# A change to a kernel

A Trainium2 kernel in Tile. Each change is traced through the code before it is run; then its result is given, and at the end why.

## The inputs

From the reference program:

~~~python
D_MODEL = 1024
BATCH = 1
SEQ = 512
DEPTH = 2
MEM_TOKENS = 256
N_BRANCH = 4
BRANCH_DIM = 512
CONV_DIM = 512
CONV_WIDTH = 3
DSA_HEADS = 8
DSA_HEAD_DIM = 64
IDX_HEADS = 8
IDX_DIM = 64
TOPK_MAX = 256
Q_BLOCK = 128
HG_HEADS = 4
HG_DK = 128
HG_DV = 128
HG_CHUNK = 64
MEM_HEADS = 4
MEM_HEAD_DIM = 128
ROPE_THETA = 500000.0
ROT_DIM = DSA_HEAD_DIM // 4
FFN_DIM = ((8 * D_MODEL // 3 + 255) // 256) * 256
EPS = 1e-6
SPLIT_SIZES = (CONV_DIM, CONV_DIM, CONV_DIM,
               DSA_HEADS * DSA_HEAD_DIM, DSA_HEAD_DIM, DSA_HEAD_DIM,
               IDX_HEADS * IDX_DIM, IDX_DIM, IDX_HEADS,
               HG_HEADS * HG_DK, HG_HEADS * HG_DK, HG_HEADS * HG_DV, HG_HEADS * HG_DV,
               MEM_HEADS * MEM_HEAD_DIM,
               N_BRANCH * D_MODEL)
IN_COLS = sum(SPLIT_SIZES)
kernel_name = 'hybrid_gated_conv_dsa_hgrn2_mem'
_drawn_inputs = setup_inputs
def setup_inputs(seed: int = 0) -> dict:
    key = jax.random.key(seed)
    ks = jax.random.split(key, 20)
    f32 = jnp.float32
    def nrm(k, shape, scale):
        return jax.random.normal(k, shape, f32) * scale
    def gain(k, shape):
        return 1.0 + 0.02 * jax.random.normal(k, shape, f32)
    return {
        'x': nrm(ks[0], (BATCH, SEQ, D_MODEL), 1.0),
        'mem': nrm(ks[1], (BATCH, MEM_TOKENS, D_MODEL), 1.0),
        'positions': jnp.broadcast_to(jnp.arange(SEQ, dtype=jnp.int32), (BATCH, SEQ)),
        'norm_mix': gain(ks[2], (DEPTH, D_MODEL)),
        'w_in': nrm(ks[3], (DEPTH, D_MODEL, IN_COLS), D_MODEL ** -0.5),
        'conv_w': nrm(ks[4], (DEPTH, CONV_WIDTH, CONV_DIM), CONV_WIDTH ** -0.5),
        'dsa_q_norm': gain(ks[5], (DEPTH, DSA_HEAD_DIM)),
        'dsa_k_norm': gain(ks[6], (DEPTH, DSA_HEAD_DIM)),
        'hgrn_lower_bounds': nrm(ks[7], (DEPTH, HG_HEADS * HG_DK), 0.5),
        'hgrn_out_norm': gain(ks[8], (DEPTH, HG_DV)),
        'mem_norm': gain(ks[9], (D_MODEL,)),
        'mem_w_kv': nrm(ks[10], (DEPTH, D_MODEL, 2 * MEM_HEADS * MEM_HEAD_DIM), D_MODEL ** -0.5),
        'mem_q_norm': gain(ks[11], (DEPTH, MEM_HEAD_DIM)),
        'mem_k_norm': gain(ks[12], (DEPTH, MEM_HEAD_DIM)),
        'w_lift': nrm(ks[13], (DEPTH, N_BRANCH, BRANCH_DIM, D_MODEL), BRANCH_DIM ** -0.5),
        'w_out': nrm(ks[14], (DEPTH, D_MODEL, D_MODEL), D_MODEL ** -0.5),
        'norm_ffn': gain(ks[15], (DEPTH, D_MODEL)),
        'ffn_w_up': nrm(ks[16], (DEPTH, D_MODEL, 2 * FFN_DIM), D_MODEL ** -0.5),
        'ffn_w_down': nrm(ks[17], (DEPTH, FFN_DIM, D_MODEL), FFN_DIM ** -0.5),
    }
def setup_inputs(seed=0):
    import zlib
    import numpy as np
    out = dict(_drawn_inputs(seed))
    spreads = {}
    factors = {'dsa_q_norm': 8.0,
     'dsa_k_norm': 8.0,
     'hgrn_lower_bounds': 4.192,
     'hgrn_out_norm': 5.98,
     'mem_norm': 8.0,
     'mem_q_norm': 8.0,
     'mem_k_norm': 8.0,
     'norm_ffn': 2.704}
    for name, (base, spread) in spreads.items():
        noise = np.random.default_rng([zlib.crc32(name.encode()), seed]).standard_normal(out[name].shape)
        drawn = base * np.exp(spread * noise) if base else spread * noise
        out[name] = __import__('jax').numpy.asarray(drawn.astype(out[name].dtype))
    for name, factor in factors.items():
        out[name] = (out[name] * factor).astype(out[name].dtype)
    return out
~~~

## The kernel

This version passes the check below. Parts that the changes do not touch are left out, as marked.

~~~python
import math
from contextlib import ExitStack
from itertools import chain
import numpy as np
import concourse.bass as bass
import concourse.tile as tile
from concourse import mybir
from concourse.masks import make_identity
from concourse._compat import with_exitstack
F32 = mybir.dt.float32
F32R = mybir.dt.float32r
I32 = mybir.dt.int32
U8 = mybir.dt.uint8
AF = mybir.ActivationFunctionType
OP = mybir.AluOpType
AX = mybir.AxisListType
PSUM = bass.MemoryType.PSUM
P = 128
S = 512
NT = S // P
D = 1024
KD = D // P
DEPTH = 2
MEM = 256
HD = 64
ROT = 16
# ... lines 27 to 31 left out
ROPE_THETA = 500000.0
C_AX, C_AB, C_AC, C_DQ, C_DK, C_IQ, C_IK = 0, 512, 1024, 1536, 2048, 2176, 2688
C_GQ, C_GF, C_GI, C_GG, C_MQ, C_GATE = 2760, 3272, 3784, 4296, 4808, 5320
REPL = -3.0e38
NONC = -2.0e38
OFF = -1.0e30
AHEAD = 3000
EARLY = ["mmbcmmbmmbsccsmmcsssmsccbmb", "mmbmmbmmcbsccsmmcsssmsccbmb"]
MM_BUFS = 3
TR_BUFS = 3
# ... lines 42 to 48 stand in the diff
SPACER = 48
R1, R2 = 6, 3
def pieces(value, bits, count):
    out, rest = [], value
    for _ in range(count):
        e = math.floor(math.log2(rest))
        q = 2.0 ** (e - bits + 1)
        c = math.floor(rest / q) * q
        out.append(c)
        rest -= c
    return out + [float(np.float32(rest))]
@with_exitstack
def hybrid_trunk(ctx: ExitStack, tc: tile.TileContext, x, mem, positions, norm_mix, w_in, conv_w,
                 dsa_q_norm, dsa_k_norm, hgrn_lower_bounds, hgrn_out_norm, mem_norm, mem_w_kv,
                 mem_q_norm, mem_k_norm, w_lift, w_out, norm_ffn, ffn_w_up, ffn_w_down, out):
    nc = tc.nc
    act, dve, pe, pool = nc.scalar, nc.vector, nc.tensor, nc.gpsimd
    consts = ctx.enter_context(tc.tile_pool(name="consts", bufs=1))
    start = ctx.enter_context(ExitStack())
    state = ctx.enter_context(tc.tile_pool(name="state", bufs=1))
    wpool = ctx.enter_context(tc.tile_pool(name="weights", bufs=2))
    psx = ctx.enter_context(ExitStack())
    bank = {}
    def mixer_banks():
# ... lines 73 to 75 left out
        bank.update(mm=lambda: pm.tile([P, 512], F32, name="mm"),
                    at=lambda: pa.tile([P, 512], F32, name="at", bufs=AT_BUFS),
                    tr=lambda: pa.tile([P, 512], F32, name="tr", bufs=TR_BUFS))
    def ffn_banks():
# ... lines 80 to 82 left out
        turn = [0]
        def down():
            turn[0] ^= 1
            return pc.tile([P, 512], F32, name="AB"[turn[0]])
# ... lines 87 to 89 left out
    sp = start.enter_context(tc.tile_pool(name="start", bufs=1))
# ... lines 91 to 94 left out
    def A(dst, src, func, **kw):
        names = tables.get(func, ())
        name = table["set"] if table["set"] in names else next(iter(names), None)
        if name is not None and name != table["set"]:
            load = act.preload_act_table_set(name)
            for u in table["users"]:
                tc.add_manual_dep(load.ins, u.name, order, reason="table set")
            table.update(set=name, load=load.ins, users=[])
        i = act.activation(dst, src, func, **kw)
        if name is not None:
            tc.add_manual_dep(i.ins, table["load"].name, order, reason="table set")
            table["users"].append(i.ins)
        return i
    def mm_ps():
        return bank["mm"]()
    def at_ps():
        return bank["at"]()
    def tr_ps():
        return bank["tr"]()
    def f(ap):
        return ap.bitcast(F32)
    consts.tile([P, SPACER], F32, name="spacer")
    ident = consts.tile([P, P], F32, name="ident")
    make_identity(nc, ident)
    ones_d = consts.tile([P, P], F32, name="ones_d")
    dve.memset(ones_d, 1.0 / D)
    ones_h = consts.tile([P, P], F32, name="ones_h")
    dve.memset(ones_h, 1.0 / P)
    eps = consts.tile([P, 1], F32, name="eps")
    dve.memset(eps, EPS)
    half = consts.tile([P, 1], F32, name="half")
    dve.memset(half, -math.log(2.0))
    one = consts.tile([P, 1], F32, name="one")
    dve.memset(one, 1.0)
    neg = consts.tile([P, P], F32, name="neg")
    dve.memset(neg, NONC)
    causal_bias = consts.tile([P, P], F32, name="causal_bias")
    dve.memset(causal_bias, 0.0)
    pool.affine_select(causal_bias, causal_bias, pattern=[[-1, P]], compare_op=OP.is_ge, fill=OFF,
                       base=0, channel_multiplier=1)
    future = consts.tile([P, P], U8, name="future")
    dve.tensor_scalar(future, causal_bias, 0.0, None, op0=OP.is_lt)
    tri_f = sp.tile([P, P], F32, name="tri_f")
    dve.memset(tri_f, 1.0)
    pool.affine_select(tri_f, tri_f, pattern=[[1, P]], compare_op=OP.is_ge, fill=0.0, base=0,
                       channel_multiplier=-1)
    tri = consts.tile([P, P], U8, name="tri")
    dve.tensor_copy(tri, tri_f)
# ... lines 143 to 169 stand in the diff
    def g_mix(l, c):
        return prm[:, l * KD + c:l * KD + c + 1]
# ... lines 172 to 180 stand in the diff
    gq_b, gk_b = [], []
    for l in range(DEPTH):
        a = sp.tile([P, HD], F32, name=f"gq_raw{l}")
        nc.gpsimd.dma_start(a, bass.AP(tensor=dsa_q_norm.tensor, offset=dsa_q_norm.offset + l * HD,
                                       ap=[[0, P], [1, HD]]))
        g = consts.tile([P, HD], F32, name=f"gq{l}")
        dve.tensor_scalar(g, a, HD ** -0.5, None, op0=OP.mult)
        gq_b.append(g)
        b = consts.tile([P, HD], F32, name=f"gk{l}")
# ... lines 190 to 192 left out
    def rstd(dst, ms, y, a):
        A(y, ms, AF.Ln, bias=eps[:, 0:1])
        A(y, y, AF.Exp, scale=-0.5, bias=half[:, 0:1])
        A(a, y, AF.Square, scale=2.0)
        dve.scalar_tensor_tensor(a, ms, EPS, a, op0=OP.add, op1=OP.mult)
        dve.scalar_tensor_tensor(dst, a, 3.0, y, op0=OP.subtract, op1=OP.mult, reverse0=True)
    def rstd_into(dst, ms, scratch, n):
        rstd(dst, ms, scratch(n), scratch(n))
    def small(n, name="small", bufs=12):
        return consts.tile([P, 8], F32, name=name, bufs=bufs)[:, :n]
    def sigmoid(dst, z, e):
        A(e, z, AF.Abs)
        A(e, e, AF.Exp, scale=-1.0)
        A(e, e, AF.Ln, bias=one[:, 0:1])
        dve.scalar_tensor_tensor(e, z, 0.0, e, op0=OP.min, op1=OP.subtract)
        A(dst, e, AF.Exp)
    class Chunk:
# ... lines 210 to 217 stand in the diff
                e = min(kt, k + self.step)
                m = (e - k) * n
                hi, lo = (wpool.tile([P, 1024], F32R, name=nm, bufs=W_BUFS)[:, :m].rearrange("p (k n) -> p k n", n=n)
                          for nm in ("w_hi", "w_lo"))
                with tc.high_priority(offset=AHEAD):
                    behind(A(hi, raw[:, k:e], AF.Copy), "mt" if "w" in first else "mt3" if k else "prm")
                    dve.tensor_sub(lo, raw[:, k:e], f(hi))
                self.parts.append((range(k, e), hi, lo))
            first["w"] = True
        def at(self, k):
            hi, lo = self.parts[k // self.step][1:]
            return hi[:, k % self.step, :], lo[:, k % self.step, :]
        def tile(self, k, j):
            hi, lo = self.at(k)
            return hi[:, j * P:(j + 1) * P], lo[:, j * P:(j + 1) * P]
    def wchunk(src, kt, n):
        return Chunk(src, kt, n)
    def pair(a, k, s=slice(None)):
        return a[0][:, k, s], a[1][:, k, s]
    def features(w, a, js, k0=0, kt=None, pss=None):
        kt = w.kt if kt is None else kt
        pss = [mm_ps() for _ in js] if pss is None else pss
        for ks, _, _ in w.parts:
            for j, ps in zip(js, pss):
                for k in ks:
                    mm3(ps, w.tile(k, j), pair(a, k0 + k), k0 + k == 0, k0 + k == kt - 1)
        return pss
    def tokens(w, a, t, ps, k0=0, kt=None):
        kt = w.kt if kt is None else kt
        for k in range(k0, k0 + w.kt):
            mm3(ps, pair(a, k, slice(t * P, (t + 1) * P)), w.at(k - k0), k == 0, k == kt - 1)
    def mm3(ps, a, b, first, last, go_on=False):
        ah, al = a
        bh, bl = b
        pe.matmul(ps, ah, bh, start=first, stop=False, skip_group_check=go_on)
        pe.matmul(ps, ah, bl, start=False, stop=False, skip_group_check=go_on)
        pe.matmul(ps, al, bh, start=False, stop=last, skip_group_check=go_on)
    x_dram = nc.dram_tensor("x_spill", [P, KD, S], F32, kind="Internal").ap()
    kv_dram = [nc.dram_tensor(f"kv{l}", [P, 4, 2, 2, MEM], F32, kind="Internal").ap() for l in range(DEPTH)]
    def new_h():
        return (state.tile([P, KD, S], F32R, name="h_hi", bufs=1),
                state.tile([P, KD, S], F32R, name="h_lo", bufs=1))
    def h_chunk(h, ssq, c, gain, xs):
        A(h[0][:, c, :], xs, AF.Copy, scale=gain)
        dve.scalar_tensor_tensor(h[1][:, c, :], xs, gain, f(h[0][:, c, :]), op0=OP.mult, op1=OP.subtract)
# ... lines 263 to 275 left out
    def norm_feature(ssq):
        ps = tr_ps()
        pe.matmul(ps, ones_d, ssq, start=True, stop=True)
# ... lines 279 to 281 left out
    def norm_token(ssq):
        ps = tr_ps()
        for t in range(NT):
            pe.matmul(ps[:, t:t + 1], ssq[:, t * P:(t + 1) * P], ones_d[:, 0:1], start=True, stop=True)
# ... lines 286 to 288 left out
    def steps(*gens):
        gens = list(gens)
        while gens:
            for g in list(gens):
                if next(g, gens) is gens:
                    gens.remove(g)
    cos2 = consts.tile([P, NT, ROT], F32, name="cos2")
    sin2 = consts.tile([P, NT, ROT], F32, name="sin2")
    pos_i = sp.tile([NT, P], I32, name="pos_i")
    nc.gpsimd.dma_start(pos_i, positions.rearrange("b (c p) -> (b c) p", p=P))
    def rope_tables():
        rp = sp
        pos_f = rp.tile([NT, P], F32, name="pos_f")
        dve.tensor_copy(pos_f, pos_i)
        ps = tr_ps()
        pe.transpose(ps[:, :NT], pos_f, ident[:NT, :NT])
# ... lines 305 to 309 left out
        for j in range(ROT // 2):
            dve.tensor_scalar(r[:, :, j], pos, float(freq[j]), None, op0=OP.mult)
# ... lines 312 to 314 left out
        def nearest(dst, src, scale):
            dve.tensor_scalar(dst, src, scale, None, op0=OP.mult)
            dve.tensor_scalar(dst, dst, 1.5 * 2.0 ** 23, None, op0=OP.add)
            dve.tensor_scalar(dst, dst, -1.5 * 2.0 ** 23, None, op0=OP.add)
        n, q, qa, y2, sn, cs, t1 = (tt(f"rope{i}") for i in range(7))
        for period, bits, count in ((2 * math.pi * 4096, 7, 5), (math.pi / 2, 9, 3)):
            nearest(n, r, 1.0 / period)
            for c in pieces(period, bits, count):
                dve.scalar_tensor_tensor(r, n, -c, r, op0=OP.mult, op1=OP.add)
        nearest(q, n, 0.25)
        dve.scalar_tensor_tensor(q, q, -4.0, n, op0=OP.mult, op1=OP.add)
        dve.scalar_tensor_tensor(qa, q, -1.0, q, op0=OP.mult, op1=OP.max)
        dve.tensor_mul(y2, r, r)
        for dst, top in ((sn, 9), (cs, 10)):
            dve.tensor_scalar(dst, y2, -1.0 / (top * (top - 1)), 1.0, op0=OP.mult, op1=OP.add)
            for k in range(top - 2, 1, -2):
                dve.tensor_mul(dst, dst, y2)
                dve.tensor_scalar(dst, dst, -1.0 / (k * (k - 1)), 1.0, op0=OP.mult, op1=OP.add)
        dve.tensor_mul(sn, sn, r)
        dve.tensor_scalar(n, qa, -1.0, 2.0, op0=OP.mult, op1=OP.add)
        dve.tensor_mul(q, q, n)
        dve.tensor_scalar(qa, qa, -1.0, 1.0, op0=OP.mult, op1=OP.add)
        for d, u, v, op in ((sin2, sn, cs, OP.add), (cos2, cs, sn, OP.subtract)):
            dve.tensor_mul(y2, u, qa)
            dve.tensor_mul(t1, v, q)
            dve.tensor_tensor(y2, y2, t1, op=op)
            for hf in range(2):
                dve.tensor_copy(d[:, :, hf * 8:hf * 8 + 8], y2.rearrange("p (a b) -> p a b", b=ROT // 2))
    h = new_h()
    mem_ss = small(2, name="mem_ss", bufs=1)
    mem_r = small(2, name="mem_r", bufs=1)
    mem_sq = sp.tile([P, D], F32, name="mem_sq")
    mt = (sp.tile([P, KD, MEM], F32R, name="mt_hi"), sp.tile([P, KD, MEM], F32R, name="mt_lo"))
    mem_r2, mem_r8 = small(8, name="mem_r2", bufs=1), small(8, name="mem_r8", bufs=1)
    def mem_in_T():
# ... lines 350 to 364 stand in the diff
        dve.tensor_copy(mem_r8.rearrange("p (a b) -> p a b", b=4), mem_r[:, :, None].to_broadcast([P, 2, 4]))
# ... lines 366 to 371 stand in the diff
                              x[0, hf * 2 * P:(hf + 1) * 2 * P, :].rearrange("(t p) d -> p t d", p=P))
        xs = small(NT, "xs", 1)
        r_t = small(NT, "rstd_t", 2)
        r_b = state.tile([P, S], F32, name="rstd", bufs=1)
        for t in range(NT):
            behind(A(mem_sq, xin[:, t, :], AF.Square, scale=D ** -0.5, accum_out=xs[:, t:t + 1]), "mt")
        rstd_into(r_t, xs, small, NT)
        ps = tr_ps()
        for t in range(NT):
            diag = sp.tile([P, P], F32, name="diag", bufs=2)
            dve.tensor_scalar(diag, ident, r_t[:, t:t + 1], float(P), op0=OP.mult, op1=OP.mult)
# ... lines 383 to 388 stand in the diff
            for t in range(NT):
                pe.transpose(ps[:, t * P:(t + 1) * P], xin[:, t, c * P:(c + 1) * P], ident)
            A(xc[:, c, :], ps, AF.Copy)
            h_chunk(h, None, c, g_mix(0, c), xc[:, c, :])
            if c % 2:
                nc.scalar.dma_start(x_dram[:, c - 1:c + 1, :], xc[:, c - 1:c + 1, :])
                yield
    def mem_kv(l):
        kv = sp.tile([P, 4, 2, 2, MEM], F32R, name="kv", bufs=1)
        for half in range(2):
            pss = [mm_ps() for _ in range(2)]
            for k0 in (0, 4):
                w = wchunk(mem_w_kv[l][k0 * P:(k0 + 4) * P, half * 512:(half + 1) * 512], 4, 512)
                for ks, _, _ in w.parts:
                    for t in range(2):
                        for k in ks:
                            mm3(pss[t], pair(mt, k0 + k, slice(t * P, (t + 1) * P)), w.at(k),
                                k0 + k == 0, k0 + k == KD - 1)
                if k0 == 0:
                    yield
            if half:
                for t in range(2):
                    ps = pss[t].rearrange("p (h d) -> p h d", d=P)
                    hi, lo = (kv[:, :, 1, e, t * P:(t + 1) * P] for e in range(2))
                    with tc.high_priority(offset=AHEAD):
                        A(hi, ps, AF.Copy, scale=mem_r[:, t:t + 1])
                        dve.scalar_tensor_tensor(lo, ps, mem_r[:, t:t + 1], f(hi), op0=OP.mult, op1=OP.subtract)
            else:
                kus = [sp.tile([P, 4, P], F32, name="ku", bufs=2) for _ in range(2)]
                ms, r = small(8), small(8, "mk_r", 2)
                for t, ku in enumerate(kus):
                    with tc.high_priority(offset=AHEAD):
                        A(ku.rearrange("p a b -> p (a b)"), pss[t], AF.Copy)
                for t, ku in enumerate(kus):
                    sq = scratch512(S).rearrange("p (a b) -> p a b", b=P)
                    A(sq, ku, AF.Square, scale=P ** -0.5)
                    dve.tensor_reduce(ms[:, 4 * t:4 * t + 4], sq, axis=AX.X, op=OP.add)
                dve.tensor_mul(ms, ms, mem_r2)
                rstd_into(r, ms, small, 8)
                dve.tensor_mul(r, r, mem_r8)
                for t, ku in enumerate(kus):
                    dve.tensor_mul(ku, ku, r[:, 4 * t:4 * t + 4, None].to_broadcast([P, 4, P]))
                for q in range(2):
                    ps = tr_ps()
                    for j in range(2):
                        for t in range(2):
# ... lines 435 to 454 stand in the diff
    dve.tensor_sub(e1, a1, mx)
    A(e0, e0, AF.Exp)
    A(e1, e1, AF.Exp)
    dve.tensor_add(sm, e0, e1)
    dve.reciprocal(sm, sm)
    dve.tensor_mul(e0, e0, sm)
    dve.tensor_mul(e1, e1, sm)
    dve.tensor_add(e1, e0, e1)
    dve.tensor_sub(e1, e1, e0)
    dve.tensor_scalar(mx, e1, 2.0 ** -60, None, op0=OP.max)
    A(mx, mx, AF.Ln)
    dve.tensor_scalar(z0, e1, 0.0, OFF, op0=OP.is_le, op1=OP.mult)
    dve.tensor_add(llb, mx, z0)
    dve.tensor_scalar(nllb, llb, -1.0, None, op0=OP.mult)
    dve.tensor_scalar(inv, e1, -1.0, 1.0, op0=OP.mult, op1=OP.add)
    dve.tensor_scalar(inv, inv, 2.0 ** -60, None, op0=OP.max)
    dve.reciprocal(inv, inv)
    def mixer(l, h, norms, cm, cf):
# ... lines 473 to 475 left out
        dve.tensor_scalar(r8_t, r_t, 8 ** -0.5, None, op0=OP.mult)
# ... lines 477 to 482 left out
        def lift(n, y, merged, last=None):
            def gates(m):
                gw = wchunk(w_in[l][:, C_GATE + n * D + m * P:C_GATE + n * D + (m + 2) * P], KD, 256)
                gs = [gate_tile()[:, :S] for _ in range(2)]
                for g, ps in zip(gs, features(gw, h, (0, 1))):
# ... lines 488 to 491 left out
                    else:
                        A(g, g, AF.Tanh, scale=0.5)
# ... lines 494 to 496 left out
            for m in range(0, KD, 2):
                if look:
                    gs, ahead = ahead, gates(m + 2) if m + 2 < KD else None
# ... lines 500 to 503 left out
                for i in range(2):
                    g, pl = gs[i], pls[i]
                    with tc.high_priority(offset=AHEAD):
                        dst = merged[:, m + i, :] if n == 3 else g
                        if n == 1:
                            dve.scalar_tensor_tensor(dst, g, 2.0, pl, op0=OP.mult, op1=OP.mult)
                        else:
                            dve.scalar_tensor_tensor(dst, g, 1.0, pl, op0=OP.add, op1=OP.mult)
# ... lines 512 to 515 left out
                yield
        def pool_(name, side="right"):
            return tc.tile_pool(name=name, bufs=1, side=side, reuse_waits="tile")
# ... lines 519 to 524 left out
        def script(steps, gens):
            for c in steps:
                next(gens[c], None)
            for name, g in gens.items():
                if name != "s":
                    for _ in g:
                        pass
        def weave(main, back, ratio):
            for _ in main:
                for _ in range(ratio):
                    next(back, None)
            for _ in back:
                pass
        def conv_branch(y):
            for c2 in range(2):
                us = [gate_tile(), gate_tile()]
                w = wchunk(w_in[l][:, C_AX + c2 * 256:C_AX + (c2 + 1) * 256], KD, 256)
# ... lines 542 to 545 left out
                yield
                w = wchunk(w_in[l][:, C_AC + c2 * 256:C_AC + (c2 + 1) * 256], KD, 256)
                for j, ps in enumerate(features(w, h, (0, 1))):
# ... lines 549 to 553 left out
                    A(v, u[:, 0:S], AF.Copy, scale=g_conv(l, 0, c))
                    dve.scalar_tensor_tensor(v, u[:, 1:S + 1], g_conv(l, 1, c), v, op0=OP.mult, op1=OP.add)
                    dve.scalar_tensor_tensor(u[:, 2:], u[:, 2:], g_conv(l, 2, c), v, op0=OP.mult, op1=OP.add)
                    dve.tensor_mul(u[:, 2:], u[:, 2:], r_b)
                yield
                w = wchunk(w_in[l][:, C_AB + c2 * 256:C_AB + (c2 + 1) * 256], KD, 256)
                for j, ps in enumerate(features(w, h, (0, 1))):
# ... lines 561 to 563 left out
                    A(y[0][:, c, :], u, AF.Copy)
                    dve.tensor_sub(y[1][:, c, :], u, f(y[0][:, c, :]))
                yield
        def mem_branch(mp, y_m):
            r2 = small(NT, "r2", 1)
            dve.tensor_mul(r2, r_t, r_t)
            for q in range(2):
                w = wchunk(w_in[l][:, C_MQ + q * 256:C_MQ + (q + 1) * 256], KD, 256)
                kvs = []
                for j in range(2):
                    k = mp.tile([P, 2, MEM], F32R, name="mk", bufs=2)
                    nc.sync.dma_start(f(k), kv_dram[l][:, 2 * q + j, 0])
                    kvs.append(k)
                qgs, rss = [], []
                for j, pq in enumerate(features(w, h, (0, 1))):
                    qh = mp.tile([P, S], F32R, name="qg_hi", bufs=2)
# ... lines 580 to 588 stand in the diff
                    ms, rs = small(NT), small(NT, "mrs", 3)
                    dve.tensor_mul(ms, pm[:, :NT], r2)
                    rstd_into(rs, ms, small, NT)
                    dve.scalar_tensor_tensor(rs, rs, P ** -0.5, r_t, op0=OP.mult, op1=OP.mult)
                    qgs.append((qh, ql))
                    rss.append(rs)
                yield
                for j in range(2):
                    hh, rs, k = 2 * q + j, rss[j], kvs[j]
                    v = mp.tile([P, 2, MEM], F32R, name="mv", bufs=MV_BUFS)
                    nc.sync.dma_start(f(v), kv_dram[l][:, hh, 1])
                    for hf in range(2):
                        ps = at_ps()
                        for i in range(2):
                            s = slice((2 * hf + i) * P, (2 * hf + i + 1) * P)
# ... lines 604 to 608 left out
                        dve.tensor_mul(mx, mx, rs[:, 2 * hf:2 * hf + 2])
                        prs = []
                        for i in range(2):
                            p = mp.tile([P, MEM], F32, name="mprob", bufs=MP_BUFS)
                            A(p, ps[:, i * MEM:(i + 1) * MEM], AF.Exp, bias=mx[:, i:i + 1],
                              scale=rs[:, 2 * hf + i:2 * hf + i + 1], accum_out=sm[:, i:i + 1])
# ... lines 615 to 617 left out
                        for i, p in enumerate(prs):
                            dve.tensor_scalar(p, p, sm[:, i:i + 1], None, op0=OP.mult)
                            for b in range(2):
                                pe.transpose(pp[:, (2 * b + i) * P:(2 * b + i + 1) * P], p[:, b * P:(b + 1) * P], ident)
                        ph, pl = (mp.tile([P, 2, 2 * P], F32R, name=nm, bufs=1) for nm in ("mpt_hi", "mpt_lo"))
                        pp = pp.rearrange("p (a b) -> p a b", b=2 * P)
                        A(ph, pp, AF.Copy)
                        dve.tensor_sub(pl, pp, f(ph))
                        py = at_ps()[:, :2 * P]
# ... lines 627 to 629 left out
                        d = slice(hf * 2 * P, (hf + 1) * 2 * P)
                        A(y_m[0][:, hh, d], py, AF.Copy)
                        dve.tensor_sub(y_m[1][:, hh, d], py, f(y_m[0][:, hh, d]))
                        yield
        def values(hv):
            for q in range(2):
                w = wchunk(w_in[l][:, C_GI + q * 256:C_GI + (q + 1) * 256], KD, 256)
                for t in range(NT):
                    ps = mm_ps()[:, :256]
                    tokens(w, h, t, ps)
                    A(hv[:, t, q * 256:(q + 1) * 256], ps, AF.Copy, scale=r_t[:, t:t + 1])
                yield
        with pool_("dsa") as dp:
# ... lines 643 to 651 left out
            def attend(t, dp2, y_b):
                n = (t + 1) * P
                s = slice(t * P, (t + 1) * P)
                for q in range(2):
                    probs = []
                    for i in range(4):
                        ps = at_ps()[:, :n]
# ... lines 659 to 661 left out
                        dve.tensor_tensor_reduce(out=p, in0=ps, in1=biases[t], scale=-1.0, scalar=-OFF * 4,
                                                 op0=OP.add, op1=OP.min, accum_out=mx)
                        A(p, p, AF.Exp, bias=mx, scale=-1.0, accum_out=sm)
                        dve.reciprocal(sm, sm)
                        A(p, p, AF.Copy, scale=sm)
                        probs.append(p)
                    pt = dp2.tile([P, NT, S], F32, name="pt", bufs=PT_BUFS)
                    for b in range(t + 1):
                        pp = tr_ps()
                        for e in range(2):
                            for i in range(2):
                                pe.transpose(pp[:, (2 * e + i) * P:(2 * e + i + 1) * P],
                                             probs[2 * i + e][:, b * P:(b + 1) * P], ident)
                        A(pt[:, b, :], pp, AF.Copy)
# ... lines 676 to 681 left out
                    hi, lo = (y_b[x][:, 2 * q:2 * q + 2, s] for x in range(2))
                    A(hi, pv, AF.Copy)
                    dve.tensor_sub(lo, pv, f(hi))
                    yield
            with pool_("idx") as ip:
# ... lines 687 to 690 left out
                def rope(u, heads, t):
# ... lines 692 to 698 left out
                    hf = ROT // 2
                    dve.tensor_sub(v[:, :, 0:hf], a[:, :, 0:hf], b[:, :, hf:])
                    dve.tensor_add(v[:, :, hf:], a[:, :, hf:], b[:, :, 0:hf])
                def headnorm(u, heads, gain):
                    sq = ip.tile([P, 4, HD], F32, name="hn_sq", bufs=1)[:, :heads]
                    A(sq, u, AF.Square, scale=HD ** -0.5)
# ... lines 705 to 710 left out
                def heads_T(dst, h0, u, heads, t):
                    ps = tr_ps()[:, :heads * HD]
                    for i in range(heads // 2):
                        pe.transpose(ps[:, i * P:(i + 1) * P], u[:, i * P:(i + 1) * P], ident)
                    ps = ps.rearrange("p (a b) -> p a b", b=P)
                    s = slice(t * P, (t + 1) * P)
                    for e in range(2):
                        d = dst[:, h0 + e:h0 + heads:2, s]
                        src = ps[e * HD:(e + 1) * HD]
                        A(d[0:HD], src, AF.Copy)
                        dve.tensor_sub(d[HD:P], src, f(d[0:HD]))
                def unit(ps, t, c0, heads):
                    u = ip.tile([P, 4, HD], F32, name="unit", bufs=3)[:, :heads]
                    A(u.rearrange("p a b -> p (a b)"), ps[:, c0:c0 + heads * HD], AF.Copy, scale=r_t[:, t:t + 1])
                    return u
                def twin(ps, t, c0, norm, dst):
                    u = ip.tile([P, 2, HD], F32, name="twin", bufs=2)
                    A(u[:, 0, :], ps[:, c0:c0 + HD], AF.Copy, scale=r_t[:, t:t + 1])
# ... lines 729 to 733 left out
                    pe.transpose(ps, u.rearrange("p a b -> p (a b)"), ident)
                    s = slice(t * P, (t + 1) * P)
                    A(dst[0][:, s], ps, AF.Copy)
                    dve.tensor_sub(dst[1][0:HD, s], ps[0:HD], f(dst[0][0:HD, s]))
# ... lines 738 to 741 left out
                def c_kv(ps, t):
                    A(vt[:, t, :], ps[:, 64:128], AF.Copy, scale=r_t[:, t:t + 1])
# ... lines 744 to 747 left out
                def c_last(ps, t):
                    A(iw[:, t, :], ps[:, 192:200], AF.Copy, scale=r8_t[:, t:t + 1])
# ... lines 750 to 758 left out
                def select(t):
                    n = (t + 1) * P
                    score = ip.tile([P, S], F32, name="score", bufs=1)[:, :n]
                    for hh in range(8):
                        ps = at_ps()[:, :n]
                        dots(ps, iqS, ikS, hh, t, n)
                        rel = ip.tile([P, S], F32, name="rel", bufs=2)[:, :n]
                        A(rel, ps, AF.Relu, scale=HD ** -0.5)
                        if hh == 0:
                            dve.tensor_scalar(score, rel, iw[:, t, 0:1], 0.0, op0=OP.mult, op1=OP.add)
                        else:
                            dve.scalar_tensor_tensor(score, rel, iw[:, t, hh:hh + 1], score, op0=OP.mult,
                                                     op1=OP.add)
                    dve.copy_predicated(score[:, t * P:], future, neg)
                    yield
                    for i in range(TOPK // 8):
# ... lines 775 to 777 left out
                        if i % 4 == 3:
                            yield
                    dve.tensor_scalar(biases[t], score, REPL, OFF, op0=OP.not_equal, op1=OP.mult)
                def projections():
                    for c0, n, handle in ((C_DK, 256, c_kv), (C_DK + 256, 256, c_iq), (C_DK + 512, 200, c_last),
                                          (C_DQ, 256, c_q(0)), (C_DQ + 256, 256, c_q(1))):
                        w = wchunk(w_in[l][:, c0:c0 + n], KD, n)
# ... lines 785 to 788 left out
                        yield
                y_m, y_a = new_y(mix2), new_y(mix)
                with pool_("memat", "left") as mp:
                    sel = chain(select(1), select(2), select(3))
                    script(EARLY[l], {"b": projections(), "c": conv_branch(y_a), "m": mem_branch(mp, y_m), "s": sel})
                mgp = cf.enter_context(pool_("mgp", "left"))
                merged = mgp.tile([P, KD, S], F32, name="merged")
# ... lines 796 to 799 left out
            with pool_("att", "left") as dp2:
                weave(chain(lift(0, y_a, merged), values(hv)), chain(*(attend(t, dp2, y_b) for t in range(NT))), R2)
        with pool_("hgrn") as hp:
# ... lines 803 to 817 left out
            def logits():
                for q in range(2):
                    for nm, base in (("zf", C_GF), ("zq", C_GQ), ("zg", C_GG)):
                        w = wchunk(w_in[l][:, base + q * 256:base + (q + 1) * 256], KD, 256)
# ... lines 822 to 825 left out
                        yield
            def head(hh):
                z, zq, zg = (zs[nm, hh] for nm in ("zf", "zq", "zg"))
                e, ls = tmp("e"), tmp("ls")
                A(e, z, AF.Abs)
                A(e, e, AF.Exp, scale=-1.0)
# ... lines 832 to 834 left out
                else:
                    A(e, e, AF.Ln, scale=inv[:, c], bias=inv[:, c])
                dve.scalar_tensor_tensor(ls, z, 0.0, e, op0=OP.min, op1=OP.subtract)
                dve.tensor_sub(z, ls, z)
                if l:
                    A(e, ls, AF.Abs, bias=nllb[:, c])
                    A(e, e, AF.Exp, scale=-1.0)
# ... lines 842 to 844 left out
                dve.tensor_tensor_scan(cum, chunk_mult, ls, 0.0, op0=OP.mult, op1=OP.add)
# ... lines 846 to 875 left out
                yield
                pa = at_ps()
# ... lines 878 to 886 left out
                for t in range(NT - 1):
                    pe.transpose(pk[:, t * P:(t + 1) * P], ks[:, t * P:(t + 1) * P], ident)
                kst = hp.tile([P, NT - 1, P], F32, name="kst")
                A(kst, pk[:, :(NT - 1) * P].rearrange("p (a b) -> p a b", b=P), AF.Copy)
# ... lines 891 to 895 left out
                for t in range(NT - 1):
                    u = pu[:, t * P:(t + 1) * P]
                    if t == 0:
                        A(st[:, 0, :], u, AF.Copy)
                    else:
                        dve.scalar_tensor_tensor(st[:, t, :], st[:, t - 1, :], dl[:, t:t + 1], u,
                                                 op0=OP.mult, op1=OP.add)
                po = at_ps()
                for t in range(NT):
                    s = slice(t * P, (t + 1) * P)
                    pe.matmul(po[:, s], hv[:, t, hh * P:(hh + 1) * P], am[:, t, :], start=True, stop=t == 0)
                    if t:
# ... lines 908 to 914 stand in the diff
                pe.matmul(pm, ones_h, osq, start=True, stop=True)
                y, a = tmp("ls"), tmp("ks")
                dve.tensor_mul(zg, zg, po)
                rstd(y, pm, y, a)
                dve.tensor_mul(y, y, zg)
                A(y_c[0][:, hh, :], y, AF.Copy)
                dve.tensor_sub(y_c[1][:, hh, :], y, f(y_c[0][:, hh, :]))
                yield
            script(HG[l], {"z": logits(), "H": chain(*(head(hh) for hh in range(4))), "l": lift(1, y_b, merged)})
# ... lines 924 to 927 left out
        sx = (res.tile([P, KD // 2, 768], F32R, name="s_hi"), res.tile([P, KD // 2, 768], F32R, name="s_lo"))
        if last_layer:
            xr = res.tile([P, NT, D], F32, name="x_tok")
        else:
            xr = res.tile([P, KD, S], F32, name="xT")
            for c in range(KD):
                nc.sync.dma_start(xr[:, c, :], x_dram[:, c, :])
        with pool_("outp") as op:
            mg = (op.tile([P, KD, S], F32R, name="mg_hi"), op.tile([P, KD, S], F32R, name="mg_lo"))
# ... lines 937 to 944 left out
            def last(m):
                A(mg[0][:, m, :], merged[:, m, :], AF.Copy, scale=0.5)
                dve.scalar_tensor_tensor(mg[1][:, m, :], merged[:, m, :], 0.5, f(mg[0][:, m, :]),
                                         op0=OP.mult, op1=OP.subtract)
# ... lines 949 to 951 left out
            def forms(m):
                square(ssq2, m, x_at(m))
                if last_layer:
                    ps = tr_ps()
                    for t in range(NT):
                        pe.transpose(ps[:, t * P:(t + 1) * P], x_at(m)[:, t * P:(t + 1) * P], ident)
                    A(xr[:, :, m * P:(m + 1) * P], ps.rearrange("p (a b) -> p a b", b=P), AF.Copy)
# ... lines 959 to 961 left out
                u, v, w, z = (gate_tile()[:, :S] for _ in range(4))
                z = z[:, :S // 2]
                a, b = slice(0, S // 2), slice(S // 2, S)
                A(u, x_at(c), AF.Copy, scale=g_ffn(l, c))
                A(v, x_at(m), AF.Copy, scale=g_ffn(l, m))
                dve.tensor_sub(w[:, a], u[:, a], u[:, b])
                dve.tensor_sub(u[:, b], v[:, b], u[:, b])
                dve.scalar_tensor_tensor(w[:, b], u[:, a], -1.0, u[:, b], op0=OP.mult, op1=OP.subtract)
                dve.scalar_tensor_tensor(z, w[:, b], -1.0, v[:, a], op0=OP.mult, op1=OP.subtract)
                for dst, n, src in ((h2, slice(c, c + 1), u), (h2, slice(m, m + 1), v)):
                    A(dst[0][:, n, :], src[:, None, :], AF.Copy)
                    dve.tensor_sub(dst[1][:, n, :], src[:, None, :], f(dst[0][:, n, :]))
                for s, src in ((slice(0, S), w), (slice(S, S + S // 2), z)):
                    A(sx[0][:, k, s], src, AF.Copy)
                    dve.tensor_sub(sx[1][:, k, s], src, f(sx[0][:, k, s]))
            residual(x_at, w_out[l], mg, KD, 256, None, None, None, done=forms)
        return h2, sx, ssq2, xr, merged
    def residual(x_at, w2d, a, kt, cols, h2, ssq2, gain, spill=False, done=None):
        for m0 in range(0, KD, cols // P):
# ... lines 981 to 983 left out
            while k0 < kt:
                n = min(per, kt - k0)
                ws.append((k0, n, wchunk(w2d[k0 * P:(k0 + n) * P, m0 * P:m0 * P + cols], n, cols)))
                k0 += n
            pss = [mm_ps() for _ in range(cols // P)]
            for js in ([range(cols // P)] if m0 + cols // P < KD else [[j] for j in range(cols // P)]):
                for k0, n, w in ws:
                    features(w, a, js, k0, kt, [pss[j] for j in js])
# ... lines 992 to 1001 left out
    def down_tokens(x_tok, w2d, a, kt, store):
        for c0 in range(0, D, 512):
            cols = slice(c0, c0 + 512)
            pss = [mm_ps() for _ in range(NT)]
            for k0 in range(0, kt, 4):
                n = min(4, kt - k0)
                w = wchunk(w2d[k0 * P:(k0 + n) * P, cols], n, 512)
                for ks, _, _ in w.parts:
                    for t in range(NT):
                        for k in ks:
                            mm3(pss[t], pair(a, k0 + k, slice(t * P, (t + 1) * P)), w.at(k),
                                k0 + k == 0, k0 + k == kt - 1)
# ... lines 1014 to 1017 left out
    class Block:
# ... lines 1019 to 1021 left out
        def rows(self, src, odd, i):
            return src.rearrange("(k e p) n -> p k e n", e=2, p=P)[:, 2 * i:2 * i + 2, odd, :]
        def load(self, src, odd):
            for i in range(2):
                nc.sync.dma_start(self.raw[:, 2 * i:2 * i + 2, :], self.rows(src, odd, i))
            return self
        def add(self, src, odd):
            for i in range(2):
                nc.gpsimd.dma_start(self.raw[:, 2 * i:2 * i + 2, :], self.rows(src, odd, i), accum_op=OP.add)
# ... lines 1031 to 1036 left out
        def split(self):
            parts = []
            for i in range(2):
                hi, lo = (wpool.tile([P, 1024], F32R, name=nm, bufs=W_BUFS)[:, :2 * self.n].rearrange("p (k n) -> p k n", n=self.n)
                          for nm in ("w_hi", "w_lo"))
                with tc.high_priority(offset=AHEAD):
                    A(hi, self.raw[:, 2 * i:2 * i + 2, :], AF.Copy)
                    dve.tensor_sub(lo, self.raw[:, 2 * i:2 * i + 2, :], f(hi))
                parts.append((hi, lo))
            return parts
    def ffn(l, h, sx, ssq, xr, spare):
# ... lines 1048 to 1055 left out
        with tc.tile_pool(name="ffn", bufs=1) as fp:
# ... lines 1057 to 1068 left out
            def product(pss, form, parts, first, mid=None):
                src, odd, s0 = form
                n = parts[0][0].shape[2]
                for i, (hi, lo) in enumerate(parts):
                    for t in range(2):
                        for k in range(2):
                            kk = 2 * i + k
                            c = kk if odd is None else 2 * kk + odd
                            mm3(pss[t][:, :n], pair(src, c, slice(s0 + t * P, s0 + (t + 1) * P)),
                                (hi[:, k, :], lo[:, k, :]), first and kk == 0, kk == 3, not first)
                    if i == 0 and mid is not None:
                        mid()
            def turn(tiles, t0, q):
                n = widths[q]
                base = 4 * (q % 3)
                for t, src in enumerate(tiles):
                    ps = tr_ps()
                    for i in range(n // P):
                        pe.transpose(ps[:, i * P:(i + 1) * P], src[:, i * P:(i + 1) * P], ident)
                    ps = ps[:, :n].rearrange("p (a b) -> p a b", b=P)
                    hi, lo = (x[:, base:base + n // P, (t0 + t) * P:(t0 + t + 1) * P] for x in a)
                    A(hi, ps, AF.Copy)
                    dve.tensor_sub(lo, ps, f(hi))
            def tmps(i, n):
                return [spare[:, 2 * i + t, :n] for t in range(2)]
            def accs(name):
                return [bank[name]() for _ in range(2)]
# ... lines 1096 to 1130 left out
            def silu_mul(dst, src, t, other):
                A(dst, src, AF.Silu, scale=norm["r"][:, t:t + 1])
                dve.scalar_tensor_tensor(dst, other, norm["n"][:, t:t + 1], dst, op0=OP.mult, op1=OP.mult)
            pending = []
            def flush():
                for args in pending:
                    turn(*args)
# ... lines 1138 to 1140 left out
            def down(q):
                g0, g1 = ends[q]
                f0, f1 = g0 * 512, min(g1 * 512, FF)
                kt = (f1 - f0) // P
# ... lines 1145 to 1197 left out
    for l in range(DEPTH):
        with ExitStack() as ctx_ffn:
            with ExitStack() as ctx_mix:
                hf, sx, ssq, xr, spare = mixer(l, h, (lambda: (norm_token(ssq), norm_feature(ssq))) if l else (lambda: norms),
# ... lines 1202 to 1222 left out
    for i, (shape, dtype) in enumerate(_OUTS):
# ... lines 1224 to 1230 left out
~~~

## The check

Each version is built for the chip and then run in the instruction-level simulator with its race detector on. The run must end, and the outputs must be finite and agree with the reference within bounds. A version can fail by a data race, a semaphore race, a deadlock, NaN or inf, wrong values, a read of memory that it has not written, or a refusal by the build. The simulator fills memory that was never written with NaN and refuses most reads of bytes that still belong to an earlier tile. Tile gives a tile its slot at its first write; tiles of one tag take their slots in the order in which the code first writes them, while other ready work may be reordered; a deadlock over slots is found when the kernel is built. The race detector takes semaphore waits and drains, with what follows from them, as order. Queue order serves between TensorE's matmuls and transposes, except in the row-tile case below; on another engine it does not order a compute instruction's write after an earlier compute instruction's read, whatever the distance. It also counts as data races, when nothing orders them, two engines on one PSUM bank and 32-partition quadrant, reads included; two matmuls from different row tiles of one tiling mode into one bank and quadrant; and two Pool instructions in which different Q7 cores both read or both write the same 16 partitions, the cores being counted from each operand's start partition. A wait on an engine's compute instruction covers its earlier compute instructions. Most reads of SBUF or PSUM bytes last written under another tensor's name are refused, padding included.

## Change 1, to the kernel above

~~~diff
--- before.py
+++ after.py
@@ -42,7 +42,7 @@
 AT_BUFS = 2
 HB = 2
 HG = ["zzzHHlHlHzzzHHHHll", "zzzHHHHllzzzHHHllH"]
-WARM = 14
+WARM, FILL = 9, 5
 LOOK = ["0000", "0010"]
 W_BUFS, RAW_BUFS, G_BUFS, PT_BUFS, PR_BUFS = 3, 2, 4, 2, 5
 MV_BUFS, MP_BUFS = 1, 3
@@ -143,27 +143,29 @@
     ps = tr_ps()
     for _ in range(WARM):
         pe.matmul(ps[:, :P], ones_d, ones_d, start=True, stop=True)
+    rows_m = sp.tile([KD, P], F32, name="rows_m")
     rows = sp.tile([P, P], F32, name="rows")
-    n_rows = 78
+    n_rows = 70
     warm = consts.tile([P, 1], F32, name="warm")
     A(warm, one, AF.Exp)
     mem_in = sp.tile([P, 2, D], F32, name="mem_in")
     for hf in range(2):
         cs = slice(hf * D // 2, (hf + 1) * D // 2)
         nc.sync.dma_start(mem_in[:, :, cs], mem[0][:, cs].rearrange("(t p) d -> p t d", p=P))
+    nc.scalar.dma_start(rows_m, mem_norm.rearrange("(c p) -> c p", p=P))
     for lo, src in ((0, norm_mix.rearrange("l (c p) -> (l c) p", p=P)),
                     (16, norm_ffn.rearrange("l (c p) -> (l c) p", p=P)),
-                    (32, mem_norm.rearrange("(c p) -> c p", p=P)),
-                    (40, conv_w.rearrange("l w (c p) -> (l w c) p", p=P)),
-                    (64, hgrn_lower_bounds.rearrange("l (c p) -> (l c) p", p=P)),
-                    (72, hgrn_out_norm), (74, mem_q_norm), (76, mem_k_norm)):
-        (nc.scalar if lo < 64 else nc.gpsimd).dma_start(rows[lo:lo + src.shape[0], :], src)
+                    (32, conv_w.rearrange("l w (c p) -> (l w c) p", p=P)),
+                    (56, hgrn_lower_bounds.rearrange("l (c p) -> (l c) p", p=P)),
+                    (64, hgrn_out_norm), (66, mem_q_norm), (68, mem_k_norm)):
+        (nc.scalar if lo < 56 else nc.gpsimd).dma_start(rows[lo:lo + src.shape[0], :], src)
+    prm_m = consts.tile([P, KD], F32, name="prm_m")
     prm = consts.tile([P, n_rows], F32, name="prm")
     first = {}
-    def parameters():
+    def parameters(dst, src, n):
         ps = at_ps()
-        pe.transpose(ps[:, :n_rows], rows[:n_rows, :], ident[:n_rows, :n_rows])
-        first["prm"] = A(prm, ps[:, :n_rows], AF.Copy)
+        pe.transpose(ps[:, :n], src[:n, :], ident[:n, :n])
+        return A(dst, ps[:, :n], AF.Copy)
     def behind(i, *names):
         for n in names:
             tc.add_manual_dep(i.ins, first[n].ins.name, order, reason="first work")
@@ -172,9 +174,9 @@
     def g_ffn(l, c):
         return prm[:, 16 + l * KD + c:16 + l * KD + c + 1]
     def g_mem(c):
-        return prm[:, 32 + c:33 + c]
+        return prm_m[:, c:c + 1]
     def g_conv(l, w, c):
-        i = 40 + (l * 3 + w) * 4 + c
+        i = 32 + (l * 3 + w) * 4 + c
         return prm[:, i:i + 1]
     def col(i):
         return prm[:, i:i + 1]
@@ -210,8 +212,10 @@
         def __init__(self, src, kt, n):
             self.kt, self.step = kt, min(kt, 1024 // n)
             raw = wpool.tile([P, 2048], F32, name="w_raw", bufs=RAW_BUFS)[:, :kt * n].rearrange("p (k n) -> p k n", n=n)
-            for k in ((0, kt // 2) if "w" not in first else (0,)):
-                e = kt if "w" in first else k + kt // 2
+            halves = first.get("n", 0) < 2
+            first["n"] = first.get("n", 0) + 1
+            for k in ((0, kt // 2) if halves else (0,)):
+                e = k + kt // 2 if halves else kt
                 nc.sync.dma_start(raw[:, k:e], src[k * P:e * P].rearrange("(k p) n -> p k n", p=P))
             self.parts = []
             for k in range(0, kt, self.step):
@@ -350,15 +354,17 @@
         def turned(c):
             ps = tr_ps()
             for t in range(2):
-                pe.transpose(ps[:, t * P:(t + 1) * P], mem_in[:, t, c * P:(c + 1) * P], ident)
+                first["turn"] = pe.transpose(ps[:, t * P:(t + 1) * P], mem_in[:, t, c * P:(c + 1) * P], ident)
             return ps
-        early = [turned(c) for c in range(TR_BUFS)]
-        parameters()
+        first["prm"] = parameters(prm_m, rows_m, KD)
         for c in range(KD):
-            ps = early[c] if c < TR_BUFS else turned(c)
+            ps = turned(c)
             first["mt" if c > 3 else "mt3"] = A(mt[0][:, c, :], ps[:, :MEM], AF.Copy, scale=g_mem(c))
             dve.scalar_tensor_tensor(mt[1][:, c, :], ps[:, :MEM], g_mem(c), f(mt[0][:, c, :]),
                                      op0=OP.mult, op1=OP.subtract)
+        ps = at_ps()
+        for _ in range(FILL):
+            behind(pe.matmul(ps[:, :P], ones_d, ones_d, start=True, stop=True), "turn")
         for t in range(2):
             A(mem_sq, mem_in[:, t, :], AF.Square, scale=D ** -0.5, accum_out=mem_ss[:, t:t + 1])
         rstd_into(mem_r, mem_ss, small, 2)
@@ -366,6 +372,9 @@
         dve.tensor_mul(mem_r2, mem_r8, mem_r8)
     norms = []
     def first_h():
+        yield
+        parameters(prm, rows, n_rows)
+        yield
         xin = sp.tile([P, NT, D], F32, name="xin")
         for hf in range(2):
             nc.sync.dma_start(xin[:, 2 * hf:2 * hf + 2, :],
@@ -383,6 +392,7 @@
             pe.matmul(ps[:, t * P:(t + 1) * P], ones_h, diag, start=True, stop=True)
         A(r_b, ps, AF.Copy)
         norms.extend((r_t, r_b))
+        yield
         xc = sp.tile([P, KD, S], F32, name="xc")
         for c in range(KD):
             ps = tr_ps()
@@ -435,20 +445,19 @@
                             pe.transpose(ps[:, (2 * j + t) * P:(2 * j + t + 1) * P], kus[t][:, 2 * q + j, :], ident)
                     ps = ps.rearrange("p (a b) -> p a b", b=MEM)
                     hi, lo = (kv[:, 2 * q:2 * q + 2, 0, e, :] for e in range(2))
-                    A(hi, ps, AF.Copy, scale=col(76 + l))
-                    dve.scalar_tensor_tensor(lo, ps, col(76 + l), f(hi), op0=OP.mult, op1=OP.subtract)
+                    A(hi, ps, AF.Copy, scale=col(68 + l))
+                    dve.scalar_tensor_tensor(lo, ps, col(68 + l), f(hi), op0=OP.mult, op1=OP.subtract)
             nc.scalar.dma_start(kv_dram[l][:, :, half], f(kv[:, :, half]))
             yield
     mem_in_T()
-    steps(mem_kv(0), first_h())
+    steps(chain(mem_kv(0), mem_kv(1)), first_h())
     rope_tables()
-    steps(mem_kv(1))
     start.close()
     H4 = 4
     llb = consts.tile([P, H4], F32, name="llb")
     nllb = consts.tile([P, H4], F32, name="nllb")
     inv = consts.tile([P, H4], F32, name="inv")
-    a0, a1 = prm[:, 64:68], prm[:, 68:72]
+    a0, a1 = prm[:, 56:60], prm[:, 60:64]
     mx, e0, e1, sm, z0 = (small(H4, name=f"lb{i}", bufs=1) for i in range(5))
     dve.tensor_max(mx, a0, a1)
     dve.tensor_sub(e0, a0, mx)
@@ -580,9 +589,9 @@
                     ql = mp.tile([P, S], F32R, name="qg_lo", bufs=2)
                     sq = scratch512(S)
                     with tc.high_priority(offset=AHEAD):
-                        A(qh, pq, AF.Copy, scale=col(74 + l))
+                        A(qh, pq, AF.Copy, scale=col(66 + l))
                         A(sq, pq, AF.Square)
-                        dve.scalar_tensor_tensor(ql, pq, col(74 + l), f(qh), op0=OP.mult, op1=OP.subtract)
+                        dve.scalar_tensor_tensor(ql, pq, col(66 + l), f(qh), op0=OP.mult, op1=OP.subtract)
                     pm = tr_ps()
                     for t in range(NT):
                         pe.matmul(pm[:, t:t + 1], sq[:, t * P:(t + 1) * P], ones_h[:, 0:1], start=True, stop=True)
@@ -908,7 +917,7 @@
                         pe.matmul(po[:, s], st[:, t - 1, :], cum[:, s], start=False, stop=True)
                 sg_ = tmp("d")
                 sigmoid(sg_, zg, sg_)
-                dve.scalar_tensor_tensor(zg, zg, col(72 + l), sg_, op0=OP.mult, op1=OP.mult)
+                dve.scalar_tensor_tensor(zg, zg, col(64 + l), sg_, op0=OP.mult, op1=OP.mult)
                 osq = tmp("e")
                 A(osq, po, AF.Square)
                 pm = tr_ps()
~~~

### Trace

1. The hunks, in order.
 - `WARM` falls from 14 to 9 and `FILL = 5` is new.
 - Start section: a new tile `rows_m` [8,128] in `sp` holds `mem_norm`. `rows` keeps 70 rows at new offsets. `prm_m` [128,8] is new and `prm` becomes [128,70]. `parameters(dst, src, n)` now takes arguments.
 - `g_mem` reads `prm_m`, and `g_conv` starts at column 32.
 - `Chunk`: the load is split in two for the first two chunks, counted in `first["n"]`.
 - `mem_in_T`: only `prm_m` is filled here. The early transposes are gone, and five filler matmuls go to an `at` bank behind `first["turn"]`.
 - `first_h`: `yield`, then `parameters(prm, rows, n_rows)`, then `yield`, and one more `yield` after `norms.extend`.
 - `mem_kv`: the column is now `68 + l`. The driver is `steps(chain(mem_kv(0), mem_kv(1)), first_h())`.
 - `a0, a1` read columns 56:64, the memory query gain reads `66 + l`, and the hgrn output gain reads `64 + l`.

2. Row map. `norm_mix` has 2·8 = 16 rows at 0..15 and `norm_ffn` has 16 at 16..31. `conv_w` has 2·3·4 = 24 at 32..55 and `hgrn_lower_bounds` has 2·4 = 8 at 56..63. The three norms take 2 rows each at 64, 66 and 68, ending at 70 = `n_rows`. The last convolution index is 32 + 5·4 + 3 = 55. `a0` is 56:60 and `a1` is 60:64. The printed readers `col(64 + l)`, `col(66 + l)` and `col(68 + l)` match. The queue test `lo < 56` sends three loads to the scalar queue and four to gpsimd, all plain F32 copies. The renumbering holds.

3. Does the small transpose have legal shapes? `pe.transpose(ps[:, :8], rows_m[:8, :], ident[:8, :8])` turns [8,128] into [128,8] in PSUM, and ScalarE copies it to `prm_m`. All 8 rows of `rows_m` come from one DMA, and D/128 = 8. ScalarE may read PSUM according to the Trainium skill's PSUM page. `g_mem(c)` for c = 0..7 stays within 8 columns and is read after `first["prm"] = parameters(prm_m, rows_m, KD)` in the code. This closes.

4. Warm-up and filler. The nine warm matmuls overwrite a `tr` tile with `start=True`, and no printed line reads it. The filler asks for `at_ps()` after `parameters` took one `at` slot, whose reader is the copy into `prm_m`; `AT_BUFS` is 2. Each filler matmul has `start=True, stop=True`, sources `ones_d`, and depends on `first["turn"]`, the transpose for c = 7, t = 1. That transpose precedes the filler and needs nothing from it, so no cycle arises.

5. Removing `early`: `turned(c)` is now called once per loop trip. For c = 0, 1, 2 it takes three `tr` slots. At c = 3 it waits for the readers of an earlier slot, which are the `A` and `scalar_tensor_tensor` of a previous trip. Those need `mt`, `prm_m`, `mem_in` and `ident`. No later instruction is needed for progress.

6. `Chunk` halves. Chunk 0 and chunk 1 have kt = 4, n = 512, so the DMA pieces are [0,2) and [2,4). Chunk 2 onward has `halves` False, giving k = 0, e = 4. Parts have step 1024 // 512 = 2 and stay inside the loaded range. `"w"` is absent only for chunk 0, so its parts depend on `"prm"` (k = 0) and `"mt3"` (k = 2). Both keys are set in `mem_in_T()`, which is called first. No key is missing.

7. Who writes `prm` before its first reader? Its only printed writer is `parameters(prm, rows, n_rows)` in `first_h`, after that generator's first `yield`. `steps` runs `for g in list(gens): next(g, gens)` with the chain first.
 - Round 1, chain: `mem_kv(0)` takes half 0, k0 = 0, builds chunk 0, issues its matmuls and stops at `if k0 == 0: yield`.
 - Round 1, `first_h`: reaches its first `yield` with nothing issued.
 - Round 2, chain: k0 = 4 builds chunk 1 and finishes `pss`. `half` is 0, so the `else` branch runs: `kus`, the norms, the transposes, then for q = 0 `A(hi, ps, AF.Copy, scale=col(68 + l))` and `scalar_tensor_tensor(lo, ps, col(68 + l), ...)`. Both read `prm[:, 68:69]`. q = 1 does the same, then come the DMA and the `yield`.
 - Round 2, `first_h`: only now is `parameters(prm, rows, n_rows)` issued.
 The code thus issues four reads of `prm` ahead of its first write.

8. Can some other line or the scheduler put the write first? `mem_in_T` fills only `prm_m`, a different tile. Nothing is left out between the two yields of `mem_kv` that would call `first_h`. Tile's dependencies follow the order in which the code issues accesses, so the later write becomes a write after those reads and cannot supply their data. The tile also receives its slot only at its first write, which has not happened at those reads. The old code called `parameters()` inside `mem_in_T()`, before any `mem_kv`, and the change removed that cover. The suspicion stands on every schedule.

9. The remaining places. `g_mix(0, c)` in `first_h` is read after the second and third yields, hence after the write. `mem_kv(1)` starts in round 5 and reads `col(69)` in round 6, also after it. The extra yield after `norms.extend` leaves no `tr` tile pending, because `r_b` was already copied from it. `first_h` takes no `mm` slots, so it does not compete for banks with the pair held across yields in `mem_kv`. The single `kv` buffer is rewritten by `mem_kv(1)` only after `mem_kv(0)`'s `kv_dram` stores, a dependency that Tile's slot release carries. `rope_tables()` now follows both `mem_kv` generators and precedes `start.close()`, so its `sp` tiles are still valid.

10. Weighing. The offsets, the small transpose, the fillers and the split loads all close. The fault is the layer-0 key scale read from `prm` in round 2, one generator turn before `prm` is written. It is certain and comes early. NaN would only follow if that read were let through, and the read of unwritten bytes comes before it. The forecast is a read of memory that was never written.

Verdict before the run: it reads memory that it has not written, or goes out of bounds (chance of passing: 3 in 100).

### Result

The version read memory that it had not written, or went out of bounds.

~~~text
RuntimeError: Attempt to read data for sbuf tensor prm_130 (id: 22) accessed memory that's uninitialized
~~~

## Trying a fix

Step 7 of the trace found this fault. The message's `prm_130` is the 70-column `prm`; its number 130 and `id: 22` appear on no printed line. A repair must issue the parameter write in round 1, ahead of the `col(68 + l)` reads.

~~~diff
--- before.py
+++ after.py
@@ -373,6 +373,6 @@
     norms = []
     def first_h():
+        parameters(prm, rows, n_rows)
         yield
-        parameters(prm, rows, n_rows)
         yield
         xin = sp.tile([P, NT, D], F32, name="xin")
~~~

In round 1 `first_h` now writes `prm` after chunk 0 and before `mem_kv(0)` reaches `col(68 + l)` in round 2. Both yields stay, so `xin` and all later work keep their turns. The transpose takes the third `at` tile and waits only for the `prm_m` copy in the first slot, so no cycle appears. Left-out lines with an old column number, or a race hidden by the first stop, remain small risks. Chance of passing: 89 in 100.

The patched version passed the check.

The run confirms that writing `prm` ahead of the round 2 reads cures the fault; the patched version was not run on a chip. It gives up one turn of delay: the transpose is now issued ahead of chunk 1's matmuls. "A repair must issue the parameter write in round 1" is too strict, since `mem_in_T` would serve too. "Waits only for the `prm_m` copy" is false: the transpose also needs the `rows` loads.

## Why change 1 failed

The rule comes from the check: a version can fail by a read of memory that it has not written, and here the read of `prm` is refused. Tile's dependencies follow the order in which the code issues accesses, so no wait can supply a read from a later write. Before the change, `parameters()` in `mem_in_T` filled the whole of `prm` before any `mem_kv` began.

A chip would be harmed too (not run): the layer-0 memory keys, stored to `kv_dram`, would be scaled by whatever those bytes held.

The trace in hindsight. The forecast was right. Step 7 decided it by counting the generator turns, and step 8 closed the escape through the scheduler. The recount agrees: four `prm` reads (two values of q, two engines), and four yields in `mem_kv(0)`, so that `mem_kv(1)` starts in turn 5 and reads `col(69)` in turn 6. The row map also recounts to 70, with three loads of `rows` on the scalar queue and four on gpsimd. The patched version retains the offsets, fillers and split loads that steps 2 to 6 closed, and it passes. Step 6 is too wide in one place: `e = 4` for chunk 2 onward, and the step of 2, hold for the chunks of `mem_kv`; a later `wchunk(..., KD, 256)` has `e = 8` and a step of 4, and its parts too stay inside the loaded range. The trace named no second fault, and the run showed none.

To carry over. When a change moves the first write of a tile's bytes into, or within, one of several interleaved generators, count the `next` turns, in list order, up to the first reader of those bytes in any generator, and check that the write is issued before it.
